# A change to a kernel

A Trainium2 kernel in raw Bass. Each change is traced through the code before it is run; then its result is given, and at the end why.

## The inputs

From the reference program:

~~~python
D_MODEL = 1024
BATCH = 1
SEQ = 512
DEPTH = 1
CHUNK = 64
N_MEM = 256
HEAD_DIM = 64
D_MIX = D_MODEL
FOX_HEADS = D_MIX // 2 // HEAD_DIM
CHK_HEADS = D_MIX // 2 // HEAD_DIM
D_FOX = FOX_HEADS * HEAD_DIM
D_CHK = CHK_HEADS * HEAD_DIM
LEFT_CHUNKS = 8
BAND = (LEFT_CHUNKS + 1) * CHUNK
MAX_REL = 128
N_REL = 2 * MAX_REL + 1
Q_BLOCK = 128
MEM_HEADS = 4
MEM_HEAD_DIM = D_MODEL // MEM_HEADS
D_FF = 4 * D_MODEL
EPS = 1e-6
D_IN = 3 * D_FOX + FOX_HEADS + 3 * D_CHK
DEPTH_2 = 2
N_MIXERS = 2
CONV_WIDTH = 31
HGRN_HEADS = 8
HGRN_DK = D_MODEL // HGRN_HEADS
HGRN_DV = D_MODEL // HGRN_HEADS
FORGET_DIM = HGRN_HEADS * HGRN_DK
D_FF_2 = 4 * D_MODEL
N_CONV_LAYERS = (DEPTH_2 + 1) // 2
N_HGRN_LAYERS = DEPTH_2 // 2
_drawn_inputs = setup_inputs
def setup_inputs(seed=0):
    out = dict(first_inputs(seed))
    for name, value in second_inputs(seed + 1).items():
        if name != "x":
            out[name + "_2"] = value
    return out
def setup_inputs(seed=0):
    import zlib
    import numpy as np
    out = dict(_drawn_inputs(seed))
    spreads = {}
    factors = {'norm1_g_2': 6.932,
     'norm2_g_2': 3.176,
     'ada_b_2': 4.649,
     'conv_dw_b_2': 25.792,
     'conv_ln_g_2': 8.0,
     'conv_ln_b_2': 45.76,
     'hgrn_lb_logits_2': 8.0,
     'hgrn_gn_g_2': 8.0}
    for name, (base, spread) in spreads.items():
        noise = np.random.default_rng([zlib.crc32(name.encode()), seed]).standard_normal(out[name].shape)
        drawn = base * np.exp(spread * noise) if base else spread * noise
        out[name] = __import__('jax').numpy.asarray(drawn.astype(out[name].dtype))
    for name, factor in factors.items():
        out[name] = (out[name] * factor).astype(out[name].dtype)
    return out
~~~

## The kernel

This version passes the check below. Parts that the changes do not touch are left out, as marked.

~~~python
import itertools
from contextlib import ExitStack
import numpy as np
import concourse.bass as bass
from concourse import mybir
F = mybir.dt.float32
FR = mybir.dt.float32r
U32 = mybir.dt.uint32
ALU = mybir.AluOpType
ACT = mybir.ActivationFunctionType
AX = mybir.AxisListType
ADD, MUL, SUB, MAX, MIN = ALU.add, ALU.mult, ALU.subtract, ALU.max, ALU.min
T = 512
KB = 8
EPS = 1e-6
NEG = -1.0e30
# ... lines 17 to 27 stand in the diff
                  ("ff_pre", 8), ("ff_post", 8), ("n1", 16), ("n2", 16), ("ada_b", 96), ("dw", 8 * TAPS),
                  ("dw_b", 8), ("ln_g", 8), ("ln_b", 8), ("lbl", 16), ("gn", 8), ("final", 8), ("c", 8)]:
# ... lines 30 to 34 left out
class Flag:
    def __init__(self, sem):
        self.sem, self.value, self.of, self.counted = sem, 0, {}, False
    def up(self, *key, by=1):
        self.value += by
        self.of[key] = self.value
        return self.sem, by
    def at(self, *key):
        return self.sem, self.of[key] if self.counted else 0
# ... lines 44 to 46 left out
    def wait_ge(self, sem, value):
        if self.e is not None and self.met.get(id(sem), 0) < value:
            self.met[id(sem)] = value
            self.e.wait_ge(sem, value)
# ... lines 51 to 53 left out
    def wait_ge(self, sem, value):
        return self
class Slots:
    def __init__(self, n):
        self.free = [(i, ()) for i in range(n)]
    def get(self):
        return self.free.pop(0)
    def put(self, i, *events):
        self.free.append((i, events))
def run(gen):
    for _ in gen:
        pass
def weave(main, side, ratio, start=0.0):
    acc = start
    for _ in main:
# ... lines 69 to 73 left out
    for _ in side:
# ... lines 75 to 106 left out
    for i, _ in enumerate(rounds):
# ... lines 108 to 112 left out
    for _ in work:
        pass
def direct(blk):
    return blk in (0, KB - 1)
def conv_first(blk):
    return 15 if blk < KB - 1 else 11
# ... lines 119 to 124 left out
class Schedule:
    def __init__(self):
# ... lines 127 to 133 stand in the diff
    def do(self, kind, **kw):
        kw["kind"] = kind
        self.items.append(kw)
    def take(self, name, k0, c0, nc_, ahead=True, keep=False):
        n = len(self.pieces)
        self.pieces.append((name, k0, c0, nc_))
        self.lows(1 if keep else 99)
        if ahead:
            self.highs(n + NSPLIT)
        if n == 0:
            self.lows()
        return n
# ... lines 146 to 169 left out
    def linear(self, tag, name, k0, c0, ncols, src, ev, width=T, nc_=256, before=None, lag=False, fresh=0, hold=1, keep=False, step=2, ahead=True, between=None):
# ... lines 171 to 220 left out
        scale = norm["scale"](0)
        for half in range(2):
# ... lines 223 to 245 left out
        parts = []
# ... lines 247 to 254 left out
        self.piece_done[n] = parts[-1]["key"]
        for p in parts:
            self.lin.put(p["b"], *ev(tag, p["i"], 0, p["b"], p["key"]))
    def linear_tm(self, tag, name, k0, c0, ncols, src, ev, width=T, keep=False):
# ... lines 259 to 272 left out
    def square(self, tag, j, blk, after, last=False, by="pool", half=None):
        if last:
            s, free = self.tmps.get() if half != 1 else (self.tail[0], ())
            self.tail = (s, ("act", "sq", tag, j))
            self.do("square", tag=tag, j=j, blk=blk, s=s, after=after, free=free, add=None, half=half)
            return
        if self.nsq == 0:
            self.do("square", tag=tag, j=j, blk=blk, s=None, after=after, free=self.acc, add=None, half=None)
            self.acc = (("act", "sq", tag, j),)
        else:
            s, free = self.tmps.get() if half != 1 else (self.part[0], ())
            self.do("square", tag=tag, j=j, blk=blk, s=s, after=after, free=free, add=self.acc, by=by, half=half)
            self.to_add = dict(tag=tag, j=j, s=s, add=self.acc)
            if half == 0:
                self.part = (s, ((by, "acc", tag, j, 0),))
                return
            self.tmps.put(s, (by, "acc", tag, j))
# ... lines 290 to 308 stand in the diff
            self.do("busy", tag=tag, n=busy, b=b, after=after)
            self.lin.put(b, ("mm", "busy", tag))
            self.acc = (("mm", "busy", tag),)
    def close_half(self, tag, size, half, out=None):
        b, after = self.lin.get()
        key, tail = ("mm", "sum", tag), self.tail
        self.do("close", tag=tag, size=size, b=b, after=after, total=self.acc if half else self.part[1], tail=tail, key=key,
                rstd_free=() if half else self.rstd_free, out=out, half=half)
        self.lin.put(b, ("act", "ln", tag) if half else ("act", "ln", tag, 0))
        if half:
# ... lines 319 to 332 stand in the diff
            self.ncol += 1
        self.do("soft_max", us=us, add=add)
# ... lines 335 to 338 left out
    def pair(self, g, p, rows):
        blk, id_ = 4 * g + p, (g, p, rows[-1])
# ... lines 341 to 347 left out
        wait = []
# ... lines 349 to 354 left out
        for units in heads:
            slot, free = self.lslots.get()
# ... lines 357 to 399 left out
    def pairs(self):
# ... lines 401 to 403 left out
        for g in range(2):
            for p in range(4):
# ... lines 406 to 412 left out
                    for h in (2 * p, 2 * p + 1):
                        self.do("rel_mask", h=h, sc=h % 2)
# ... lines 415 to 460 stand in the diff
        for j in range(KB):
            s, free = self.tmps.get()
            self.do("mod", tag=tag, j=j, s=s, half=half,
                    after=(*free, (*self.x_event(before, j), *(end if j >= KB - 2 else ()))))
            if j:
                self.do("mod_lo", tag=tag, j=j - 1, s=held, half=half)
                self.tmps.put(held, ("lo", tag, j - 1, *end))
            held = s
            yield
        self.do("mod_lo", tag=tag, j=KB - 1, s=held, half=half)
        self.tmps.put(held, ("lo", tag, KB - 1, *end))
        if half != 0:
            self.rstd_free = (("dve", "mod", tag, KB - 1),)
# ... lines 474 to 477 left out
        return dict(close=lambda half: self.close_half(tag, 1024, half), scale=lambda half: self.scale(tag, before, half),
                    second=second)
    def ffn(self, tag, w1, r1, w2, r2, src, scaled, ev2, between=None, norm=None):
# ... lines 481 to 499 left out
    def to_x(self, tag, gate, before, last, part=0):
        def ev(t, j, b, half=None):
# ... lines 502 to 508 left out
    def build(self):
        do = self.do
# ... lines 511 to 513 left out
        src = ("h", "mix")
# ... lines 515 to 568 left out
        def rest():
            yield from self.linear("q2", "w_in", 0, 256, 256, src, to_q(2), lag=True)
            yield from self.linear("k2", "w_in", 0, 768, 256, src, to_k(2), lag=True)
            yield from self.linear("q4", "w_in", 0, 1544, 256, src, to_q(4), lag=True)
            yield from self.linear("k4", "w_in", 0, 2056, 256, src, to_k(4), lag=True)
            yield from self.linear_tm("v1", "w_in", 0, 2568, 512, src, to_v(1))
            yield from self.linear("q6", "w_in", 0, 1800, 256, src, to_q(6), lag=True)
            for j in range(4):
                do("mem", j=j)
            yield from mem_squares()
            yield from self.linear("k6", "w_in", 0, 2312, 256, src, to_k(6), lag=True)
            yield from mem_kv()
# ... lines 581 to 586 left out
        def mem_kv():
# ... lines 588 to 595 left out
            def to_mv(t, i, c, b, key):
                do("ev_mv", lin=key, i=i, c=c, b=b)
                return (("act", "mv", i, c),)
# ... lines 599 to 607 stand in the diff
                do("mix_lo", j=j - 1, s=held)
                self.tmps.put(held, ("lo", "y", j - 1))
# ... lines 610 to 612 left out
        self.rstd_free = (("dve", "ynorm", KB - 1),)
        def to_block(tag):
            def ev(t, j, b):
                if j == KB - 1:
                    self.square(tag, j, ("bank", b), (("mm", "lin", t, j),), last=True)
                do("ev_block", tag=tag, lin=t, j=j, b=b)
                if j < KB - 1:
# ... lines 620 to 626 stand in the diff
            self.rstd_free = (("dve", "mq", j),)
            return (("dve", "mq", j),)
        queries = (self.linear("mq", "w_mq", 0, 0, 1024, ("h", "mem_pre"), to_mq,
                        before=lambda: self.close("mem_pre", 1024), fresh=4, hold=5))
# ... lines 631 to 657 left out
        for _ in range(12):
            next(queries)
        outward = self.linear("w_mo", "w_mo", 0, 0, 1024, ("h", "mo"), to_block("mem_post"), fresh=2, step=1)
        for n, _ in enumerate(stagger((munit(h, i) for h in range(4) for i in range(4)), 1)):
# ... lines 662 to 667 left out
        def to_y(q):
            def ev(t, j, b):
                do("ev_y", q=q, lin=t, j=j, b=b)
# ... lines 671 to 676 stand in the diff
            do("cond")
# ... lines 678 to 680 left out
            for ch in range(6):
# ... lines 682 to 693 left out
                do("ada_sum", ch=ch, b=b, after=after)
# ... lines 695 to 702 stand in the diff
        shifts, chain, slots, abank = Slots(2), {}, {}, {}
        def to_a(t, j, b):
            abank[t[1]] = b
            return (("dve", "u", t[1]),)
        def to_u(blk):
            def ev(t, j, b):
                s, free = self.tmps.get()
                do("ev_u", lin=t, b=b, s=s, a=abank[blk], blk=blk, after=free)
                self.tmps.put(s, ("dve", "u", blk))
                return (("act", "sig", blk),)
            return ev
        def taps_dve(blk, ks):
            for k in ks:
                if k == 0:
                    chain[blk] = self.obk.get()
                do("tap", blk=blk, k=k, o=chain[blk][0], after=chain[blk][1] if k == 0 else (), last=k == conv_first(blk) - 1)
                if k == conv_first(blk) - 1:
                    self.obk.put(chain[blk][0], ("dve", "tap", blk, k))
        def taps_pe(blk):
            b, free = self.lin.get()
            do("conv_pe", blk=blk, k0=conv_first(blk), slot=slots[blk], b=b, after=free)
            shifts.put(slots[blk], ("mm", "conv", blk))
            return b
        def conv_sum(blk, b):
            do("conv_sum", blk=blk, b=b, taps=conv_first(blk))
            self.lin.put(b, ("dve", "c", blk))
            if blk < EARLY:
# ... lines 730 to 751 stand in the diff
            mu["s"], free = self.tmps.get()
            do("ln_mean", b=mu["b"], after=after, total=self.acc, s=mu["s"], free=free)
# ... lines 754 to 800 stand in the diff
        do("conv_sum", blk=KB - 1, b=last, taps=conv_first(KB - 1))
        self.lin.put(last, ("dve", "c", KB - 1))
        do("ln_var", j=KB - 2, b=vb, after=(), first=False, last=False)
        db, free = self.lin.get()
# ... lines 805 to 812 left out
        b, after = self.lin.get()
# ... lines 814 to 817 left out
        self.acc = (("mm", "mean"),)
# ... lines 819 to 826 left out
        self.rstd_free = (("dve", "lng", KB - 1),)
# ... lines 828 to 833 left out
        src = ("h", "r1")
# ... lines 835 to 946 left out
        final = []
# ... lines 948 to 964 left out
        for _ in range(12 + lead):
# ... lines 966 to 970 left out
        alongside((next(last) for _ in range(7)), self.paced(beside_scan(KB - 1)), [16 / 7.3 * p for p in pace])
# ... lines 972 to 1011 left out
        rb = {}
# ... lines 1013 to 1024 left out
def build_program(nc, a):
    plan = Schedule()
    with ExitStack() as ctx:
        def sem(name):
            return ctx.enter_context(nc.semaphore(name))
        def sb(stack, name, shape, dt=F):
            return stack.enter_context(nc.sbuf_tensor(name, shape, dt))
# ... lines 1032 to 1044 left out
        s_mm = Flag(sem("s_psum_ready"))
        s_whi, s_wlo, s_wlo_pool = (Flag(sem(f"s_weight_{n}")) for n in ("high", "low", "low_by_pool"))
        s_hi, s_lo = Flag(sem("s_block_high")), Flag(sem("s_block_low"))
        s_act, s_dve, s_pool = Flag(sem("s_act_tile")), Flag(sem("s_dve_tile")), Flag(sem("s_pool_tile"))
        flags = {"mm": s_mm, "act": s_act, "dve": s_dve, "pool": s_pool, "hi": s_hi, "lo": s_lo}
        LANDED = 16
        xT = sb(ctx, "xT", [128, KB, T])
# ... lines 1052 to 1056 left out
        tmp = sb(ctx, "tmp", [128, NTMP, T])
        rstd = sb(ctx, "rstd", [128, T])
        nacc = sb(ctx, "nacc", [128, T])
# ... lines 1060 to 1062 left out
        mod = sb(ctx, "mod", [128, 96])
        modA = sb(ctx, "modA", [128, 32])
        ident, ones = cst[:, 0:128], cst[:, 128:256]
        banks = [ctx.enter_context(nc.psum_tensor(f"bank{i}", [128, T], F)) for i in range(8)]
        def vc(name, j):
            return vec[:, VEC[name] + j:VEC[name] + j + 1]
# ... lines 1069 to 1077 left out
        with ExitStack() as st:
            st.enter_context(nc.sbuf_tensor("keep", [128, 26, T], F))
            mP = sb(st, "mP", [128, 2, 2, T])
        with ExitStack() as st:
            hidH = sb(st, "hidH", [128, KB, T], FR)
# ... lines 1083 to 1088 stand in the diff
            uc = sb(st, "uc", [128, KB, T + 31])
            yc = sb(st, "yc", [128, KB, T])
# ... lines 1091 to 1104 left out
        def view(t, offset, dims, p0=0, parts=None):
            base = t[:]
# ... lines 1107 to 1112 stand in the diff
        mq = [qk[:, j, :] for j in range(8)]
        ymix = [qk[:, 12 + j, :] for j in range(4)] + [vt[:, 1, j, :] for j in range(4)]
        cond = small[:, 200:208]
        lb, lo = small[:, 208:216], small[:, 216:224]
        def block(name, j):
            if name in ("ymix", "bank"):
                return ymix[j] if name == "ymix" else banks[j][:]
# ... lines 1120 to 1126 stand in the diff
            return (hidH, hidL) if src[0] == "hid" else (hH, hL)
        def piece(n):
            name, k0, c0, nc_ = plan.pieces[n]
# ... lines 1130 to 1136 left out
        def first_half(x):
            name, k0, c0, nc_ = plan.pieces[0]
# ... lines 1139 to 1159 left out
        def event(ev):
            if ev[0] == "x":
                return s_x[ev[1]], LANDED
            if ev[0] == "rows":
                return s_rows, LANDED
            return flags[ev[0]].at(*ev[1:])
# ... lines 1166 to 1182 left out
        def tensor_program(pe):
            mm = pe.e.matmul
            for it in plan.items:
                kind = it["kind"]
# ... lines 1187 to 1193 stand in the diff
                    c, end = cols(it["half"]) if it.get("half") is not None else (slice(0, it["width"]), ())
                    ready = end if it.get("split") else ()
# ... lines 1196 to 1242 left out
                elif kind == "close_rows":
# ... lines 1244 to 1246 left out
                    pe.wait_ge(*event(it["tail"][1]))
# ... lines 1248 to 1252 left out
                elif kind == "close" and it["total"] is not None:
# ... lines 1254 to 1258 left out
                    if tail is not None:
                        pe.wait_ge(*event((*tail[1], *end)))
                        m = mm(out[:, c], ones, tmp[:, tail[0], c], start=False, stop=True)
                    m.then_inc(*s_mm.up("sum", it["tag"], *end))
                elif kind == "busy":
# ... lines 1264 to 1273 stand in the diff
                    pe.wait_ge(*s_dve.at("k", blk))
                    for u in it["us"]:
                        pb, i, w, c0 = u["pb"], u["i"], u["w"], u["c0"]
# ... lines 1277 to 1279 left out
                elif kind in ("turn", "mturn"):
                    u = it["u"]
                    pe.wait_ge(*s_dve.at("div", u["id"]))
                    c0 = u.get("c0", 0)
# ... lines 1284 to 1430 left out
        def scalar_program(act):
# ... lines 1432 to 1442 left out
            for it in plan.items:
# ... lines 1444 to 1472 left out
                elif kind == "close_rows":
# ... lines 1474 to 1479 left out
                    do(out, out, ACT.Exp, scale=-0.5).then_inc(*s_act.up("row_rstd", it["tag"]))
                elif kind == "close":
                    r = rstd[:]
                    if it["tag"] == "fox":
                        r = yr[:]
                        act.wait_ge(*s_pool.at("bias", (0, 7, 3)))
# ... lines 1486 to 1488 left out
                    root = banks[it["out"][0]][:] if it["out"] else r
# ... lines 1490 to 1492 left out
                    act.wait_ge(*event((*it["key"], *end)))
                    do(r[:, c], banks[it["b"]][:, c], ACT.Ln, bias=vc("eps", 0), scale=1.0 / it["size"]).then_inc(
# ... lines 1495 to 1500 stand in the diff
                elif kind == "out" and it["by"] == "act":
                    store(act, it)
                elif kind == "out_gain":
# ... lines 1504 to 1514 stand in the diff
                    act.wait_ge(*s_act.at("row_rstd", "mix"))
                    do(vt[:, g, i, c:c + 256], banks[it["b"]][:, 0:256], ACT.Copy, scale=small[:, 224 + i:225 + i]).then_inc(
                        *s_act.up("v", g, i, c))
                elif kind == "ev_gate":
# ... lines 1519 to 1524 left out
                    do(e, e, ACT.Exp, scale=-1.0).then_inc(*s_act.up("gate", 2))
                    act.wait_ge(*s_act.at("gate", 2))
                    do(e, e, ACT.Ln, bias=1.0).then_inc(*s_act.up("gate", 3))
                elif kind == "soft_exp":
                    for u in it["us"]:
                        c = u["c"]
                        nm, rs = small[:, c + 1:c + 2], small[:, c + 2:c + 3]
                        c0 = u.get("c0", 0)
                        L = Lb[:, u["l"], c0:c0 + u["w"]]
# ... lines 1534 to 1811 left out
        def vector_program(dve):
            e = dve.e
            for it in plan.items:
# ... lines 1815 to 1849 left out
                    e.scalar_tensor_tensor(out=qk[:, it["blk"], :], in0=banks[it["b"]][:], scalar=0.125, in1=rstd[:],
                                           op0=MUL, op1=MUL).then_inc(*s_dve.up("q", it["blk"]))
# ... lines 1852 to 1856 left out
                    e.tensor_tensor(qk[:, 8 + it["blk"], :], banks[it["b"]][:], rstd[:], MUL).then_inc(
                        *s_dve.up("k", it["blk"]))
# ... lines 1859 to 1916 left out
                    e.tensor_copy(qk[:, it["blk"], :], banks[6 + it["o"]][:]).then_inc(*s_dve.up("y", it["blk"]))
# ... lines 1918 to 1924 left out
                elif kind == "ev_mk":
# ... lines 1926 to 1929 left out
                    dve.wait_ge(*s_pool.at("macc", 7))
                    e.tensor_tensor(mkv[:, j, :], banks[it["b"]][:, 0:256], mr[:, 0:256], MUL).then_inc(*s_dve.up("mk", j))
                elif kind == "mix_norm":
# ... lines 1933 to 1935 left out
                    if j < 4:
                        dve.wait_ge(*s_act.at("rstd", "fox"))
                    else:
                        dve.wait_ge(*s_act.at("rstd", "chk"))
                    dve.wait_ge(*s_dve.at("y", j))
                    e.scalar_tensor_tensor(out=tmp[:, it["s"], :], in0=qk[:, j, :], scalar=vc("mix_out", j),
                                           in1=yr[:] if j < 4 else rstd[:], op0=MUL, op1=MUL).then_inc(
                        *s_dve.up("ynorm", j))
                elif kind == "mix_lo":
# ... lines 1945 to 1950 stand in the diff
                    dve.wait_ge(*s_act.at("rstd", tag))
                    dve.wait_ge(*(s_dve.at("y", 3, j) if tag == "ff_post" else s_act.at("y", tag, j)))
                    for ev in it.get("after", ()):
                        dve.wait_ge(*event(ev))
                    e.scalar_tensor_tensor(out=y if it["z"] is None else banks[it["z"]][:], in0=y, scalar=vc(GAIN[tag], j),
                                           in1=rstd[:] if it["rb"] is None else banks[it["rb"]][:], op0=MUL,
                                           op1=MUL).then_inc(*s_dve.up("post", tag, j))
                elif kind == "post_x" and not it["pool"]:
                    tag, j = it["tag"], it["j"]
                    dve.wait_ge(*s_dve.at("post", tag, j))
                    if tag == "mix_post":
                        dve.wait_ge(s_x[j // 2], LANDED)
                    else:
                        dve.wait_ge(*event(plan.x_event("mem_post" if tag == "ff_post" else "mix_post", j)))
                    z = block(it["src"], j) if it["z"] is None else banks[it["z"]][:]
                    e.tensor_tensor(xT[:, j, :], xT[:, j, :], z, ADD).then_inc(*s_dve.up("x", tag, j))
# ... lines 1967 to 1975 left out
                    e.scalar_tensor_tensor(out=hL[:, j, :], in0=xT[:, j, :], scalar=vc(GAIN[it["nxt"]], j),
                                           in1=hH[:, j, :].bitcast(F), op0=MUL, op1=SUB).then_inc(*s_lo.up(it["nxt"], j))
# ... lines 1978 to 2229 left out
                    e.scalar_tensor_tensor(out=xT[:, j, c], in0=xT[:, j, c], scalar=vc("final", j), in1=banks[it["rb"]][:, c],
                                           op0=MUL, op1=MUL).then_inc(*s_dve.up("out", j, *end))
        def pool_program(pool):
            e = pool.e
            for it in plan.items:
# ... lines 2235 to 2246 left out
                elif kind == "square" and it["add"] is not None and it["by"] == "pool":
                    c, end = cols(it["half"])
                    pool.wait_ge(*s_act.at("sq", it["tag"], it["j"], *end))
                    for ev in it["add"]:
# ... lines 2251 to 2256 stand in the diff
                    L = Lb[:, u["l"], u["c0"]:u["c0"] + w]
                    for ev in u["lfree"]:
# ... lines 2259 to 2261 left out
                    e.tensor_tensor(L, gates(u["sc"])[:, 0:w], mstrip[:, 384 - 128 * i:512], ADD).then_inc(
                        *s_pool.up("bias", u["id"]))
                elif kind == "rel_mask":
                    pool.wait_ge(s_rel[it["sc"]], LANDED * (it["h"] // 2 + 1))
                    e.memset(cneg[0:64, it["sc"], 448:512], NEG).then_inc(*s_pool.up("rel", it["h"]))
                elif kind == "mem_square" and it["j"]:
# ... lines 2268 to 2271 left out
                    else:
                        pool.wait_ge(*s_pool.at("macc", j - 1))
# ... lines 2274 to 2313 left out
                    e.tensor_tensor(out, eye, w, MUL).then_inc(*s_pool.up("wdiag", blk))
# ... lines 2315 to 2320 left out
                        e.tensor_copy(nacc[:], yc[:, blk, :]).then_inc(*s_pool.up("mean", blk))
                    else:
                        e.tensor_tensor(nacc[:], nacc[:], yc[:, blk, :], ADD).then_inc(*s_pool.up("mean", blk))
# ... lines 2324 to 2420 left out
        k0 = conv_first(b)
# ... lines 2422 to 2425 left out
    parts = [_columns(x["g_mix_pre"][0]), bf, np.full((128, 1), EPS, f32), _columns(x["g_fox_out"][0]), _columns(x["g_chk_out"][0]),
             _columns(x["g_mix_post"][0]), _columns(x["g_mem_kv"][0]), _columns(x["g_mem_pre"][0]),
             _columns(x["g_mem_post"][0]), _columns(x["g_ff_pre"][0]), _columns(x["g_ff_post"][0]),
             _columns(x["norm1_g_2"].reshape(-1)), _columns(x["norm2_g_2"].reshape(-1)),
             _columns(x["ada_b_2"].reshape(-1)), dw, _columns(x["conv_dw_b_2"][0]), _columns(x["conv_ln_g_2"][0]),
             _columns(x["conv_ln_b_2"][0]), _columns(x["hgrn_lb_logits_2"].reshape(-1)),
# ... lines 2432 to 2466 left out
~~~

## The check

Each version is built for the chip and then run in the instruction-level simulator with its race detector on. The run must end, and the outputs must be finite and agree with the reference within bounds. A version can fail by a data race, a semaphore race, a deadlock, NaN or inf, wrong values, a read of memory that it has not written, or a refusal by the build. The simulator fills memory that was never written with NaN and refuses most reads of bytes that still belong to an earlier tile.

## Change 1, to the kernel above

~~~diff
--- before.py
+++ after.py
@@ -17,11 +17,13 @@
 NRAW, NSPLIT, NTMP = 2, 3, 5
 TAPS = 31
 QUADS = 5
-BY_POOL = (0, 2, 4, 5)
+BY_POOL = (1, 3, 5, 7)
 BUSY = 3
 EARLY = 6
+AHEAD = (0, 0, 2, 4, 6, 8, 9, 3)
 OUT_POOL = 2
-RW, RM = 1.87, 0.52
+RW, RM = 1.87, 0.62
+JOIN_BUSY = 6
 VEC = {}
 _n = 0
 for _name, _w in [("mix_pre", 8), ("bf", 1), ("eps", 1), ("mix_out", 8), ("mix_post", 8), ("mem_kv", 8), ("mem_pre", 8), ("mem_post", 8),
@@ -127,7 +129,8 @@
         self.items, self.pieces, self.piece_done = [], [], {}
         self.made, self.owed, self.due = 0, [], []
         self.lin, self.obk, self.tmps = Slots(6), Slots(2), Slots(NTMP)
-        self.acc, self.nsq, self.tail, self.direct, self.rstd_free = (), 0, None, None, ()
+        self.acc, self.nsq, self.tail, self.rstd_free = (), 0, None, ()
+        self.tails = {}
         self.ncol, self.nbusy, self.hidden = 0, 0, None
         self.to_add, self.beside = None, None
         self.build()
@@ -290,19 +293,14 @@
             self.acc = ((by, "acc", tag, j),)
         self.nsq += 1
     def close(self, tag, size, busy=0, out=None):
-        if self.direct is not None:
-            b, after, total, tail = self.direct[0], (), None, None
-            key = self.direct[1]
-            self.direct = None
-        else:
-            b, after = self.lin.get()
-            total, tail, key = self.acc, self.tail, ("mm", "sum", tag)
-            self.tail = None
-            if tail is not None:
-                self.tmps.put(tail[0], key)
+        b, after = self.lin.get()
+        total, tail, key = self.acc, self.tail, ("mm", "sum", tag)
+        self.tail = None
+        if tail is not None:
+            self.tmps.put(tail[0], key)
         self.do("close", tag=tag, size=size, b=b, after=after, total=total, tail=tail, key=key, rstd_free=self.rstd_free,
                 out=out, half=None)
-        self.lin.put(b, ("act", "ln", tag))
+        self.lin.put(b, ("act", "xsq" if tag == "ff_pre" else "ln", tag))
         self.acc, self.nsq = (key,), 0
         if busy:
             b, after = self.lin.get()
@@ -319,14 +317,6 @@
             self.tail = None
             self.tmps.put(tail[0], key)
             self.acc, self.nsq = (key,), 0
-    def square_mm(self, tag, j):
-        if j == 0:
-            self.direct_bank = self.lin.get()
-        s, free = self.tmps.get()
-        b, after = self.direct_bank
-        self.do("square_mm", tag=tag, j=j, b=b, after=after, s=s, free=free)
-        self.tmps.put(s, ("mm", "sqm", tag, j))
-        self.direct = (b, ("mm", "sqm", tag, j))
     def softmax(self, us, add):
         for u in us:
             u["c"] = 4 * (self.ncol % 16)
@@ -415,46 +405,71 @@
                 for rows in ((0, 1), (2,), (3,)):
                     yield self.pair(g, p, rows)
     def post_pre(self, tag, nxt, src):
-        if nxt is None:
-            rb, free = self.lin.get()
-            self.close(tag, 1024, busy=BUSY, out=(rb, free))
-            for j in range(KB):
-                pool = j in BY_POOL
-                z, free = (None, ()) if pool else self.lin.get()
-                self.do("post", tag=tag, src=src, j=j, rb=rb, z=z, after=free)
-                self.do("post_x", tag=tag, src=src, j=j, pool=pool, z=z)
-                if not pool:
-                    self.lin.put(z, ("dve", "x", tag, j))
-            for j in range(KB):
-                self.square_mm(tag, j)
-            self.lin.put(rb, ("dve", "post", tag, KB - 1))
-        else:
-            self.close(tag, 1024, busy=BUSY)
-            add = {}
-            for j in range(KB):
-                self.do("post", tag=tag, src=src, j=j, rb=None, z=None)
-                if j:
-                    self.do("pre_lo", tag=tag, nxt=nxt, j=j - 1)
-                self.do("post_x", tag=tag, src=src, j=j, pool=False, z=None)
-                self.do("pre_hi", tag=tag, nxt=nxt, j=j)
-                if j < 4:
-                    self.to_add = None
-                    self.square(nxt, j, ("xT", j), (self.x_event(tag, j),), by="dve")
-                    add[j + 2], self.to_add = self.to_add, None
-                if add.get(j) is not None:
-                    self.do("add_square", **add[j])
-            self.do("pre_lo", tag=tag, nxt=nxt, j=KB - 1)
-            def rest():
-                for j in range(4, KB):
-                    self.square(nxt, j, ("xT", j), (self.x_event(tag, j),))
-            self.beside = rest
+        self.close(tag, 1024, busy=BUSY)
+        add = {}
+        for j in range(KB):
+            self.do("post", tag=tag, src=src, j=j, rb=None, z=None)
+            if j:
+                self.do("pre_lo", tag=tag, nxt=nxt, j=j - 1)
+            self.do("post_x", tag=tag, src=src, j=j, pool=False, z=None)
+            self.do("pre_hi", tag=tag, nxt=nxt, j=j)
+            if j < 4:
+                self.to_add = None
+                self.square(nxt, j, ("xT", j), (self.x_event(tag, j),), by="dve")
+                add[j + 2], self.to_add = self.to_add, None
+            if add.get(j) is not None:
+                self.do("add_square", **add[j])
+        self.do("pre_lo", tag=tag, nxt=nxt, j=KB - 1)
+        def rest():
+            for j in range(4, KB):
+                self.square(nxt, j, ("xT", j), (self.x_event(tag, j),))
+        self.beside = rest
         self.rstd_free = (("dve", "post", tag, KB - 1),)
     def x_event(self, tag, j):
         pool = tag == "ff_post" and j in BY_POOL
         return ("pool" if pool else "dve", "x", tag, j)
-    def mod_norm(self, tag, before):
-        self.close(tag, 1024, busy=BUSY)
-        run(self.scale(tag, before, None))
+    def join_part(self, j):
+        for kind, key in (("cross", ("dve", "cross")), ("gsq", ("act", "gsq"))):
+            s, free = self.tmps.get() if j else (None, ())
+            self.do(kind, j=j, s=s, free=free)
+            if j == KB - 1:
+                self.tails[kind] = s
+            elif j:
+                self.tmps.put(s, ("dve" if kind == "cross" else "pool", kind + "_sum", j))
+    def join(self):
+        (by, fy), (bq, fq), (bp, fp), (rb, fr), (w, fw) = (*(self.lin.get() for _ in range(4)), self.tmps.get())
+        self.do("join", by=by, bq=bq, bp=bp, rb=rb, w=w, after=(*fy, *fq, *fp), root_free=fr, sum_free=fw, total=self.acc,
+                ty=self.tail[0], tq=self.tails["gsq"], tp=self.tails["cross"], rstd_free=self.rstd_free)
+        for s, key in ((self.tail[0], "y"), (self.tails["gsq"], "q"), (self.tails["cross"], "p")):
+            self.tmps.put(s, ("mm", "join", key))
+        self.lin.put(by, ("act", "ln", "ff_post"))
+        self.lin.put(bq, ("dve", "join", 0))
+        self.lin.put(bp, ("dve", "join", 1))
+        self.tail, self.nsq = None, 0
+        b, after = self.lin.get()
+        self.do("busy", tag="join", n=JOIN_BUSY, b=b, after=after)
+        self.lin.put(b, ("mm", "busy", "join"))
+        self.acc = (("mm", "busy", "join"),)
+        def post(j):
+            if j < KB:
+                self.do("post", tag="ff_post", src="yff", j=j, rb=rb, z=None)
+        def add(j):
+            if j < KB:
+                self.do("post_x", tag="ff_post", src="yff", j=j, pool=j in BY_POOL, z=None)
+        for j in range(2):
+            post(j)
+            add(j)
+        for j in range(KB):
+            s, free = self.tmps.get()
+            self.do("mod", tag="c1", j=j, s=s, half=None, after=(*free, self.x_event("ff_post", j)))
+            post(j + 2)
+            self.do("mod_lo", tag="c1", j=j, s=s, half=None)
+            self.tmps.put(s, ("lo", "c1", j))
+            add(j + 2)
+            if j == 2:
+                self.tmps.put(w, ("act", "ln", "c1"))
+        self.lin.put(rb, ("dve", "post", "ff_post", KB - 1))
+        self.rstd_free = (("dve", "mod", "c1", KB - 1),)
     def scale(self, tag, before, half):
         end = (0,) if half == 0 else ()
         held = None
@@ -599,9 +614,10 @@
             yield from self.linear_tm("mv", "w_mv", 0, 0, 1024, ("h", "mem"), to_mv, width=256)
             yield from self.linear("mk", "w_mk", 0, 0, 1024, ("h", "mem"), to_mk, width=256, lag=True)
         alongside(stagger(self.pairs(), 2, second=True), rest(), [RW])
-        self.close("chk", 512, busy=BUSY)
         held = None
         for j in range(KB):
+            if j == 2:
+                self.close("chk", 512)
             s, free = self.tmps.get()
             do("mix_norm", j=j, s=s, after=free)
             if j:
@@ -620,7 +636,7 @@
                     self.square(tag, j, ("ymix", j), (("act", "y", tag, j),))
                 return (("act", "y", tag, j),)
             return ev
-        run(self.linear("w_out", "w_out", 0, 0, 1024, ("h", "y"), to_block("mix_post"), fresh=2))
+        run(self.linear("w_out", "w_out", 0, 0, 1024, ("h", "y"), to_block("mix_post"), fresh=4))
         self.post_pre("mix_post", "mem_pre", "ymix")
         def to_mq(t, j, b):
             do("ev_mq", lin=t, j=j, b=b)
@@ -671,6 +687,7 @@
                 who = "act" if q == 0 else "dve"
                 if q == 3:
                     self.square("ff_post", j, ("yff", j), ((who, "y", q, j),), last=j == KB - 1)
+                    self.join_part(j)
                 return ((who, "y", q, j),)
             return ev
         def ada():
@@ -695,8 +712,7 @@
                 self.lin.put(b, ("act", "arow", ch))
                 yield
         run(weave(self.ffn("ff_pre", "w_ff1", 0, "w_ff2", 0, ("h", "ff_pre"), True, to_y), ada(), RM, start=-12.0))
-        self.post_pre("ff_post", None, "yff")
-        self.mod_norm("c1", "ff_post")
+        self.join()
         do("ada_mod", ch=5)
         src = ("h", "c1")
         do("pads")
@@ -730,22 +746,28 @@
                 do("mean", blk=blk, after=self.acc)
                 self.acc = (("pool", "mean", blk),)
         def both():
-            ns = [self.take("conv_in", 0, c, 128, ahead=c == 0) for c in (0, 1024)]
+            ns = [self.take("conv_in", 0, c, 256, ahead=c == 0) for c in (0, 1024)]
             parts = []
-            for n, t in zip(ns, "ag"):
-                b, free = self.lin.get()
-                parts.append(dict(n=n, m=0, b=b, after=free, key=("lin", (t, 0), 0), j=0))
+            for blk in range(2):
+                for n, t in zip(ns, "ag"):
+                    b, free = self.lin.get()
+                    parts.append(dict(n=n, m=128 * blk, b=b, after=free, key=("lin", (t, blk), 0), j=0))
             for k in range(0, KB, 2):
-                do("lin", nc=128, src=src, width=T, parts=parts, ks=(k, k + 1))
+                do("lin", nc=256, src=src, width=T, parts=parts, ks=(k, k + 1))
                 if k == 2:
                     self.lows()
             for n in ns:
-                self.piece_done[n] = parts[1]["key"]
-            for p, ev in zip(parts, (to_a, to_u(0))):
+                self.piece_done[n] = parts[-1]["key"]
+            for p, ev in zip(parts, (to_a, to_u(0), to_a, to_u(1))):
                 self.lin.put(p["b"], *ev(p["key"][1], 0, p["b"]))
             self.highs(ns[1] + NSPLIT)
-            do("shift_first", blk=0, slot=slots[0], after=())
             self.lows()
+        def copies(blk, free):
+            if direct(blk):
+                do("shift_first", blk=blk, slot=slots[blk], after=free)
+            else:
+                do("park", blk=blk)
+            do("shift", blk=blk, slot=slots[blk], after=free)
         mu = {}
         def mean():
             mu["b"], after = self.lin.get()
@@ -754,47 +776,46 @@
             for j in range(EARLY):
                 do("ln_centre", j=j, **mu)
             self.tmps.put(mu["s"], ("pool", "cen", EARLY - 1))
-        for blk in range(KB):
+        def diagonal(blk):
             slots[blk], free = shifts.get()
+            do("wdiag", blk=blk, k0=conv_first(blk), slot=slots[blk], after=free)
+            return free
+        frees = [diagonal(blk) for blk in range(2)]
+        both()
+        for blk in range(2):
+            copies(blk, frees[blk])
+        taps_dve(0, range(conv_first(0)))
+        sums = {}
+        for blk in range(2, KB):
             final = blk == KB - 1
-            if blk:
-                run(self.linear(("a", blk), "conv_in", 0, 128 * blk, 128, src, to_a, nc_=128, keep=final))
-                do("wdiag", blk=blk, k0=conv_first(blk), slot=slots[blk], after=free)
-                if final:
-                    mean()
-                    for j in range(3):
-                        do("ln_square", j=j)
-                    owed, self.owed = self.owed, []
-                run(self.linear(("g", blk), "conv_in", 0, 1024 + 128 * blk, 128, src, to_u(blk), nc_=128,
-                                keep=final, ahead=not final))
-            else:
-                do("wdiag", blk=blk, k0=conv_first(blk), slot=slots[blk], after=free)
-                both()
-            if not direct(blk):
-                do("park", blk=blk)
+            run(self.linear(("a", blk), "conv_in", 0, 128 * blk, 128, src, to_a, nc_=128, keep=final))
             if final:
-                do("shift_first", blk=blk, slot=slots[blk], after=free)
-            do("shift", blk=blk, slot=slots[blk], after=free)
+                mean()
+                for j in range(3):
+                    do("ln_square", j=j)
+                owed, self.owed = self.owed, []
+            run(self.linear(("g", blk), "conv_in", 0, 1024 + 128 * blk, 128, src, to_u(blk), nc_=128, keep=final,
+                            ahead=not final))
+            for j in (0, 1) if blk == 2 else (blk - 1,):
+                sums[j] = taps_pe(j)
+            copies(blk, diagonal(blk))
             if final:
                 for j in range(3, EARLY):
                     do("ln_square", j=j)
                 self.owed = owed
                 self.highs(len(self.pieces) - 1 + NSPLIT)
-            if blk:
-                b = taps_pe(blk - 1)
-            early = 5 if blk < KB - 1 else 3
-            taps_dve(blk, range(early))
-            if blk:
-                conv_sum(blk - 1, b)
-            if blk < KB - 1:
-                taps_dve(blk, range(early, conv_first(blk)))
+            if blk == 2:
+                conv_sum(0, sums[0])
+            taps_dve(blk - 1, range(AHEAD[blk - 1], conv_first(blk - 1)))
+            conv_sum(blk - 1, sums[blk - 1])
+            taps_dve(blk, range(AHEAD[blk]))
         self.lows()
         do("ln_centre", j=KB - 2, **mu)
         do("ln_square", j=KB - 2)
         vb, vfree = self.lin.get()
         for j in range(EARLY):
             do("ln_var", j=j, b=vb, after=vfree, first=j == 0, last=False)
-        taps_dve(KB - 1, range(3, conv_first(KB - 1)))
+        taps_dve(KB - 1, range(AHEAD[KB - 1], conv_first(KB - 1)))
         last = taps_pe(KB - 1)
         do("ln_centre", j=KB - 1, **mu)
         self.lin.put(mu["b"], ("dve", "cen", KB - 1))
@@ -1083,6 +1104,7 @@
             hidL = sb(st, "hidL", [128, KB, T], FR)
             yff = sb(st, "yff", [128, KB, T])
             araw = sb(st, "araw", [128, 2, 2048])
+            xsq = sb(st, "xsq", [128, T])
             aacc = sb(st, "aacc", [128, 2048])
             arow = sb(st, "arow", [128, 512])
         with ExitStack() as st:
@@ -1107,6 +1129,7 @@
             step, n = base.ap[0]
             return bass.AP(tensor=base.tensor, offset=offset + p0 * step, ap=[[step, parts or n], *dims])
         yr = mstrip
+        psum, qsum = araw[:, 0, 0:T], araw[:, 0, T:2 * T]
         memx = [qk[:, 8 + j, :].rearrange("p (b t) -> p b t", b=2) for j in range(4)]
         mkv = qk[:, 8:12, :].rearrange("p a (b t) -> p (a b) t", b=2)
         mvv = vt[:, 0, :, :].rearrange("p a t -> p (a t)").rearrange("p (m n) -> p m n", m=2)
@@ -1120,7 +1143,7 @@
             return {"xT": xT, "qk": qk, "yff": yff}[name][:, j, :]
         def by_pool(n):
             name, k0, c0, nc_ = plan.pieces[n]
-            return name == "conv_in" or name == "conv_out" and c0 < 512
+            return name == "conv_in" and nc_ == 128 or name == "conv_out" and c0 < 512
         def low(n):
             return s_wlo_pool if by_pool(n) else s_wlo
         def operand(src):
@@ -1187,7 +1210,7 @@
                 for ev in it.get("after", ()) if kind in ("scores", "turn", "mscores", "mturn", "mvalues", "close",
                                                           "close_rows", "busy", "mem_close", "ada_sum",
                                                           "conv_pe", "ln_mean", "ln_rest", "diag", "level",
-                                                          "turn_keys", "states", "hout", "hsum", "square_mm") else ():
+                                                          "turn_keys", "states", "hout", "hsum", "join") else ():
                     pe.wait_ge(*event(ev))
                 if kind == "lin":
                     nc_, src = it["nc"], it["src"]
@@ -1264,10 +1287,21 @@
                     for i in range(it["n"]):
                         m = mm(banks[it["b"]][:], ones, xT[:, 0, :] if it.get("x") else nacc[:], start=True, stop=True)
                     m.then_inc(*s_mm.up("busy", it["tag"]))
-                elif kind == "square_mm":
-                    pe.wait_ge(*s_act.at("sqm", it["tag"], it["j"]))
-                    mm(banks[it["b"]][:], ones, tmp[:, it["s"], :], start=it["j"] == 0, stop=it["j"] == KB - 1).then_inc(
-                        *s_mm.up("sqm", it["tag"], it["j"]))
+                elif kind == "join":
+                    by, bq, bp = (banks[it[x]][:] for x in ("by", "bq", "bp"))
+                    for ev in it["total"]:
+                        pe.wait_ge(*event(ev))
+                    mm(by, ones, nacc[:], start=True, stop=False)
+                    pe.wait_ge(*s_dve.at("cross_sum", KB - 2))
+                    mm(bp, ones, psum, start=True, stop=False)
+                    pe.wait_ge(*s_act.at("sq", "ff_post", KB - 1))
+                    mm(by, ones, tmp[:, it["ty"], :], start=False, stop=True).then_inc(*s_mm.up("join", "y"))
+                    pe.wait_ge(*s_pool.at("gsq_sum", KB - 2))
+                    mm(bq, ones, qsum, start=True, stop=False)
+                    pe.wait_ge(*s_act.at("gsq", KB - 1))
+                    mm(bq, ones, tmp[:, it["tq"], :], start=False, stop=True).then_inc(*s_mm.up("join", "q"))
+                    pe.wait_ge(*s_dve.at("cross", KB - 1))
+                    mm(bp, ones, tmp[:, it["tp"], :], start=False, stop=True).then_inc(*s_mm.up("join", "p"))
                 elif kind == "scores":
                     blk = it["blk"]
                     pe.wait_ge(*s_dve.at("q", blk))
@@ -1495,6 +1529,9 @@
                         *s_act.up("ln", it["tag"], *end))
                     act.wait_ge(*s_act.at("ln", it["tag"], *end))
                     do(root[:, c], r[:, c], ACT.Exp, scale=-0.5).then_inc(*s_act.up("rstd", it["tag"], *end))
+                    if it["tag"] == "ff_pre":
+                        act.wait_ge(*event(plan.x_event("mem_post", KB - 1)))
+                        do(xsq[:], banks[it["b"]][:], ACT.Copy).then_inc(*s_act.up("xsq", it["tag"]))
                     if it["tag"] == "final":
                         act.wait_ge(*s_act.at("rstd", "final", *end))
                         do(r[:, c], r[:, c], ACT.Exp, scale=-0.5).then_inc(*s_act.up("rstd_sb", "final", *end))
@@ -1504,11 +1541,34 @@
                     j = it["j"]
                     act.wait_ge(*s_act.at("sq", "m2x", j))
                     do(xT[:, j, :], xT[:, j, :], ACT.Copy, scale=vc("final", j)).then_inc(*s_act.up("out_gain", j))
-                elif kind == "square_mm":
+                elif kind == "gsq":
+                    j = it["j"]
                     for ev in it["free"]:
                         act.wait_ge(*event(ev))
-                    act.wait_ge(*event(plan.x_event(it["tag"], it["j"])))
-                    do(tmp[:, it["s"], :], xT[:, it["j"], :], ACT.Square).then_inc(*s_act.up("sqm", it["tag"], it["j"]))
+                    act.wait_ge(*s_dve.at("y", 3, j))
+                    if j == 0:
+                        act.wait_ge(*s_dve.at("ada", 5, KB - 1, 1))
+                    do(tmp[:, it["s"], :] if j else qsum, yff[:, j, :], ACT.Square, scale=vc("ff_post", j)).then_inc(
+                        *s_act.up("gsq", j))
+                elif kind == "join":
+                    for ev in it["rstd_free"]:
+                        act.wait_ge(*event(ev))
+                    act.wait_ge(*s_mm.at("join", "y"))
+                    do(rstd[:], banks[it["by"]][:], ACT.Ln, bias=vc("eps", 0), scale=1.0 / 1024).then_inc(
+                        *s_act.up("ln", "ff_post"))
+                    for ev in it["root_free"]:
+                        act.wait_ge(*event(ev))
+                    for ev in it["sum_free"]:
+                        act.wait_ge(*event(ev))
+                    act.wait_ge(*s_act.at("ln", "ff_post"))
+                    do(tmp[:, it["w"], :], rstd[:], ACT.Exp, scale=-0.5).then_inc(*s_act.up("root", "ff_post"))
+                    do(banks[it["rb"]][:], rstd[:], ACT.Exp, scale=-0.5).then_inc(*s_act.up("rstd", "ff_post"))
+                    act.wait_ge(*s_act.at("rstd", "ff_post"))
+                    act.wait_ge(*s_dve.at("join", 4))
+                    do(rstd[:], tmp[:, it["w"], :], ACT.Ln, bias=vc("eps", 0), scale=1.0 / 1024).then_inc(
+                        *s_act.up("ln", "c1"))
+                    act.wait_ge(*s_act.at("ln", "c1"))
+                    do(rstd[:], rstd[:], ACT.Exp, scale=-0.5).then_inc(*s_act.up("rstd", "c1"))
                 elif kind == "ev_v":
                     g, i, c = it["g"], it["i"], it["c"]
                     act.wait_ge(*s_mm.at(*it["lin"]))
@@ -1945,6 +2005,37 @@
                     j = it["j"]
                     dve.wait_ge(*s_hi.at("y", j))
                     e.tensor_tensor(hL[:, j, :], tmp[:, it["s"], :], hH[:, j, :].bitcast(F), SUB).then_inc(*s_lo.up("y", j))
+                elif kind == "cross":
+                    j = it["j"]
+                    for ev in it["free"]:
+                        dve.wait_ge(*event(ev))
+                    dve.wait_ge(*s_dve.at("y", 3, j))
+                    dve.wait_ge(*event(plan.x_event("mem_post", j)))
+                    if j == 0:
+                        dve.wait_ge(*s_dve.at("ada", 5, KB - 1, 1))
+                    out = tmp[:, it["s"], :] if j else psum
+                    e.scalar_tensor_tensor(out=out, in0=yff[:, j, :], scalar=vc("ff_post", j), in1=xT[:, j, :],
+                                           op0=MUL, op1=MUL).then_inc(*s_dve.up("cross", j))
+                    if 0 < j < KB - 1:
+                        dve.wait_ge(*s_dve.at("cross", j))
+                        e.tensor_tensor(psum, psum, out, ADD).then_inc(*s_dve.up("cross_sum", j))
+                elif kind == "join":
+                    w, root = tmp[:, it["w"], :], banks[it["rb"]][:]
+                    dve.wait_ge(*s_act.at("root", "ff_post"))
+                    dve.wait_ge(*s_mm.at("join", "q"))
+                    e.tensor_tensor(w, banks[it["bq"]][:], w, MUL).then_inc(*s_dve.up("join", 0))
+                    dve.wait_ge(*s_mm.at("join", "p"))
+                    dve.wait_ge(*s_dve.at("join", 0))
+                    e.scalar_tensor_tensor(out=w, in0=banks[it["bp"]][:], scalar=2.0, in1=w, op0=MUL, op1=ADD).then_inc(
+                        *s_dve.up("join", 1))
+                    dve.wait_ge(*s_act.at("rstd", "ff_post"))
+                    dve.wait_ge(*s_dve.at("join", 1))
+                    e.tensor_tensor(w, root, w, MUL).then_inc(*s_dve.up("join", 2))
+                    dve.wait_ge(*s_dve.at("join", 2))
+                    dve.wait_ge(*s_act.at("xsq", "ff_pre"))
+                    e.tensor_tensor(w, w, xsq[:], ADD).then_inc(*s_dve.up("join", 3))
+                    dve.wait_ge(*s_dve.at("join", 3))
+                    e.tensor_scalar(w, w, 0.0, None, MAX).then_inc(*s_dve.up("join", 4))
                 elif kind == "post":
                     tag, j = it["tag"], it["j"]
                     y = block(it["src"], j)
@@ -2251,6 +2342,14 @@
                         pool.wait_ge(*event(ev))
                     e.tensor_tensor(nacc[:, c], nacc[:, c], tmp[:, it["s"], c], ADD).then_inc(
                         *s_pool.up("acc", it["tag"], it["j"], *end))
+                elif kind == "gsq" and 0 < it["j"] < KB - 1:
+                    j = it["j"]
+                    pool.wait_ge(*s_act.at("gsq", j))
+                    if j == 1:
+                        pool.wait_ge(*s_act.at("gsq", 0))
+                    else:
+                        pool.wait_ge(*s_pool.at("gsq_sum", j - 1))
+                    e.tensor_tensor(qsum, qsum, tmp[:, it["s"], :], ADD).then_inc(*s_pool.up("gsq_sum", j))
                 elif kind == "bias" and it["u"]["g"] == 0:
                     u = it["u"]
                     i, w = u["i"], u["w"]
~~~

### Trace

1. Hunks in order.
 - Constants: `BY_POOL` (1,3,5,7), `AHEAD`, `RM` 0.62, `JOIN_BUSY`.
 - Schedule state: `direct` goes, `tails` comes. `close` loses its direct branch, and the ff_pre bank is freed by `("act","xsq")`.
 - `square_mm` removed; `post_pre` keeps one path; `mod_norm` replaced by `join_part` and `join` (`tmp`, four lin banks, `rstd`).
 - chk close moves to j=2 without busy; w_out `fresh=4`; `join_part` called in `to_y` at q=3.
 - Conv: `both` covers blocks 0 and 1 with 256-wide pieces; `copies`, `diagonal` and the tap order are new.
 - Buffers: `xsq` 2 KiB; `psum`, `qsum` are views of `araw[:,0]`. `by_pool` needs `nc_ == 128`.
 - Engine code for cross, gsq, join, xsq.

2. Algebra. The new x is x + root·g·y, so its square sum is xsq + 2·root·P + root²·Q. DVE forms w = Q·w, then 2P + w, then root·w, then `w + xsq`, then the max with 0. `cross` gives g·y·x and `gsq` gives (g·y)² through `scale=vc("ff_post", j)`. `xsq` copies the ff_pre sum, which is of xT after mem_post. The values match.

3. Do eight partials reach the sums? Cross j=0 writes `psum`; j=1..6 write a tmp and add it; j=7 keeps its tmp for the second matmul. The add waits `s_dve.at("cross", j)`, a cumulative DVE count, so the earlier `cross_sum` is covered too. `gsq` does the same, with pool waiting `gsq_sum j-1`, or `gsq 0` when j=1. PE waits `cross_sum 6`, `gsq_sum 6`, and both index-7 events. Complete.

4. Is `psum`/`qsum` still ada data? Both first writers wait `s_dve.at("ada", 5, KB - 1, 1)`, by its name the last DVE read of `araw`. That read implies its DMA landed.
 The other question is a deadlock: the cross at j=0 sits on DVE and must follow that ada item in plan order. `weave` starts at -12 with 0.62 per main step. The ada yields are partly left out; with 19 per chunk the item comes in side call 112, and 112 + 12 = 124 credits need about 200 main steps. The 1024-wide linears at about 32 steps each (20 for the first, with `fresh=4`) put the first q=3 output near step 216. The rise from 0.52 (about 238 steps) fits this need. The exact count lies in left-out lines, so this is a likely closure only.

5. tmp slots: five. At q=3 each j takes up to three (square, cross, gsq). For j<7 each is put back with its consumer's event (pool acc, `cross_sum`, `gsq_sum`). At j=7 three stay held, leaving two. `join` takes `w`, then puts three back on `("mm","join",...)`, leaving four for `mod`. `w` returns at j=2 on `("act","ln","c1")`. The list is never empty.

6. Banks in `join`. Four of six lin banks; PE waits fy, fq, fp; ACT waits `root_free` before writing rb. The three sums have a bank each, so no group's first matmul clears another's bits in a shared bank, the hazard in the Trainium skill's PSUM page. `by` is freed after ACT's Ln, `bq` after join 0, `bp` after join 1, `rb` after post 7. The busy matmul gets a fifth bank and reads `nacc`, whose next writer waits `("mm","busy","join")`. DVE operands have one PSUM input each (`bq` with w, `bp` with w, root with w), which is legal.

7. ACT and DVE in `join`: ACT waits mm y, writes Ln into `rstd`, `w`, then rb. DVE waits `root` and mm q before touching w. Join 2 waits `rstd ff_post`, so rb is written before it is read. ACT then waits `rstd ff_post` and join 4 before overwriting `rstd`. No cycle: join 4 needs nothing later from ACT.
 Post now overwrites `yff` in place while ACT's squares read it? Post waits `s_act.at("rstd", "ff_post")`, a later cumulative count on ACT. Pool's xT add follows DVE post, hence follows cross. Ordered.

8. `xsq` memory. It stands after hidH, hidL, yff and araw, 64 KiB into its stack. The `keep`+`mP` stack ends at 52 + 8 = 60 KiB, so mP does not meet it. The write follows the ff_pre sum and `x_event("mem_post", 7)`. Its reader is DVE join 3. A conv tile could overlay it: pool reaches `wdiag` only after post_x j=7 (7 is in `BY_POOL`), which waits DVE post 7, after join. `aacc` and `arow` only shift. Other stacks are partly left out.

9. mod loop: post 0, add 0, post 1, add 1; then mod 0, post 2, mod_lo 0, add 2. `mod` waits `x_event("ff_post", j)`, which names pool for odd j, matching `pool=j in BY_POOL`. The DVE order has each post before the pool add it feeds; at j=7 the guards skip. No wait points forward on one engine.

10. chk close at j=2: mix_norm 0 and 1 need only fox's `rstd`; j≥4 waits chk, placed before it. The tail tmp plus two others fit in five. The removed busy leaves `acc` as the sum key, still a valid guard of `nacc`. The `fresh=4` logic is left out; mq runs with 4.

11. `both`: columns 0–255 and 1024–1279; four banks of six. Parts run a0, g0, a1, g1, and the zip gives `to_a, to_u(0), to_a, to_u(1)`, so `abank[0]` and `abank[1]` are set before use. The loop then takes blk 2..7. The 256-wide pieces are split by the non-pool engine, with `low` following the same predicate.

12. Shift slots: two. Diagonals 0 and 1 take both. At blk 2, `taps_pe(0)` and `taps_pe(1)` put both before `diagonal(2)`; later each blk puts one and takes one. Pool's wdiag(2) waits conv 0, which PE issues after lin g2. The g2 low must come before it on pool, and `run(self.linear(("g", blk)...` precedes `diagonal(blk)`. Its emission inside `linear` is partly left out, but `take` calls `self.lows`.

13. Taps: block 0 runs 0..14; blk 2 does block 1 from 0..14 and 2 from 0..1; blk 3 finishes 2..14; blk 7 finishes block 6 from 9..14 and does 0..2 of block 7; the tail does 3..10. Each tap occurs once. Block 0's last tap reads its obk slot before block 2 reuses it, with DVE counts between. `mean()` at blk 7 needs sums 0–5; conv_sum(5) was at blk 6. In place.

14. No certain fault was found. The riskiest access is the write of `psum`/`qsum` over `araw`, closed by `s_dve.at("ada", 5, KB - 1, 1)`; the remaining risk is that this wait precedes its increment in the plan. The forecast is a pass.

Verdict before the run: it passes the check (chance of passing: 77 in 100).

### Result

The version passed the check.

## Why change 1 passed

A near version failed with a data race:

~~~text
RaceCondition: Single-core race (core 0)
WRITE(xT) without proper synchronization with prior op READ(xT) which is PE instruction #3817, but this WRITE is only synchronized with PE instructions through #3811.
Prior Instruction I-12451 :  PE Matmult out=[dt.float32@bank0_set:[[512, 128], [1, 512]]] in=[dt.float32@xT_set:[[4096, 128], [1, 512]], dt.float32@cst_set+128:[[256, 128], [1, 128]]] start_tensor_calc=True stop_tensor_calc=True tile_size=(128, 128) tile_position=(0, 0)  update:S[s_psum_ready]++1
[cut]
~~~

From that version to this one:

~~~diff
--- before.py
+++ after.py
@@ -448,7 +448,7 @@
         self.tail, self.nsq = None, 0
         b, after = self.lin.get()
-        self.do("busy", tag="join", n=JOIN_BUSY, b=b, after=after, x=True)
+        self.do("busy", tag="join", n=JOIN_BUSY, b=b, after=after)
         self.lin.put(b, ("mm", "busy", "join"))
-        self.acc = (("mm", "join", "y"),)
+        self.acc = (("mm", "busy", "join"),)
         def post(j):
             if j < KB:
~~~

The easiest place to break was the filler matmul batch that `join` issues after the three column sums. With `x=True`, the PE line `xT[:, 0, :] if it.get("x") else nacc[:]` makes it read `xT` block 0. Those matmuls come after the `join` sums on PE. The next writer of `xT` block 0 is `post_x` with j=0, on DVE. Its chain through `post`, `rstd` and the join steps reaches PE no further than the sums (`"join", "y"`, `"q"`, `"p"`). The message fits: the WRITE of `xT` is synchronized with PE "only" through #3811, while the reader is #3817, exactly `JOIN_BUSY` = 6 instructions later. The pair is named by tensor; that the write is `post_x` j=0 is likely, as the writer's id is cut.

In this version the batch omits `x=True`, so it reads `nacc`. `self.acc = (("mm", "busy", "join"),)` then makes the next writer of `nacc` wait for the last filler matmul: in the conv part, `do("mean", blk=blk, after=self.acc)`. The other new read of `xT`, in `cross`, is ordered after the earlier write by `dve.wait_ge(*event(plan.x_event("mem_post", j)))`, and it stands on DVE before `post`, which `post_x` follows.

The rule comes from the message and the code: a write must be ordered after every earlier read of the same bytes on another engine, here by a wait that covers the increment of that PE read or of a later matmul.

On a chip. No chip run of this version is shown, and a pass in the simulator leaves that open.

The trace in hindsight. The forecast was right. Step 6 decided it: "The busy matmul gets a fifth bank and reads `nacc`, whose next writer waits `("mm","busy","join")`". Step 14 ranked the `araw` overlay as riskiest instead; the near version shows the filler's operand was the fragile one.



Steps 4, 8, 10 and 12 lean on left-out lines: the ada yields, stack sizes, `fresh` and `linear`. The pass settles, for the simulator, step 4's doubt about the order of ada and cross, and the overlay and `fresh=4` doubts.

To carry over. When filler matmuls are added behind a sum, check that the next writer of their operand waits for the last filler's increment or a later matmul's, and not merely for the sum before it.
